# A change to a kernel

A Trainium2 kernel in raw Bass. Each change is traced through the code before it is run; then its result is given, and at the end why.

## The inputs

From the reference program:

~~~python
D_MODEL = 1024
BATCH = 1
SEQ = 256
DEPTH = 2
GRID_W = 64
CTX_LEN = 256
HEAD_DIM = 64
A_HEADS = 8
A_KV_HEADS = 2
A_GROUP = A_HEADS // A_KV_HEADS
B_HEADS = 4
C_GROUPS = 4
C_GROUP_DIM = 64
C_WIDTH = C_GROUPS * C_GROUP_DIM
POOL_WINDOWS = (2, 4, 8, 16)
NA_WIN_ROWS = 8
NA_WIN_COLS = 16
Q_BLOCK = 128
ROPE_THETA = 10000.0
AXIS_ROPE_DIM = HEAD_DIM // 2
N_BRANCHES = 3
D_FF = 2816
N_EXPERTS = 8
TOP_K = 2
D_FF_EXPERT = 3584
N_DENSE_LAYERS = (DEPTH + 1) // 2
N_MOE_LAYERS = DEPTH // 2
EPS = 1e-6
A_Q = A_HEADS * HEAD_DIM
A_KV = A_KV_HEADS * HEAD_DIM
B_W = B_HEADS * HEAD_DIM
IN_SPLITS = (A_Q, A_KV, A_KV, B_W, B_W, B_W, C_WIDTH, N_BRANCHES * D_MODEL)
IN_COLS = sum(IN_SPLITS)
kernel_name = "hybrid_parallel_gqa_natten_pool_moe_diffusion"
_drawn_inputs = setup_inputs
def setup_inputs(seed: int = 0) -> dict:
    key = jax.random.key(seed)
    ks = jax.random.split(key, 32)
    f32 = jnp.float32
    D = D_MODEL
    def nrm(k, shape, scale):
        return jax.random.normal(k, shape, f32) * scale
    return {
        "x": nrm(ks[0], (BATCH, SEQ, D), 1.0),
        "c": nrm(ks[1], (BATCH, D), 1.0),
        "ctx": nrm(ks[2], (BATCH, CTX_LEN, D), 1.0),
        "c_ctx": nrm(ks[3], (D,), 1.0),
        "w_mod": nrm(ks[4], (DEPTH, D, 6 * D), 0.5 * D ** -0.5),
        "b_mod": nrm(ks[5], (DEPTH, 6 * D), 0.02),
        "norm1_g": 1.0 + nrm(ks[6], (DEPTH, D), 0.02),
        "norm2_g": 1.0 + nrm(ks[7], (DEPTH, D), 0.02),
        "w_in": nrm(ks[8], (DEPTH, D, IN_COLS), D ** -0.5),
        "q_norm_g": 1.0 + nrm(ks[9], (DEPTH, HEAD_DIM), 0.02),
        "k_norm_g": 1.0 + nrm(ks[10], (DEPTH, HEAD_DIM), 0.02),
        "na_rel_bias": nrm(ks[11], (DEPTH, B_HEADS, 2 * NA_WIN_ROWS - 1, 2 * NA_WIN_COLS - 1), 0.5),
        "pool_w": nrm(ks[12], (DEPTH, C_GROUPS, C_GROUP_DIM, C_GROUP_DIM), C_GROUP_DIM ** -0.5),
        "pool_scale": 1.0 + nrm(ks[13], (DEPTH, C_WIDTH), 0.1),
        "w_branch_a": nrm(ks[14], (DEPTH, A_Q, D), A_Q ** -0.5),
        "w_branch_b": nrm(ks[15], (DEPTH, B_W, D), B_W ** -0.5),
        "w_branch_c": nrm(ks[16], (DEPTH, C_WIDTH, D), C_WIDTH ** -0.5),
        "w_out": nrm(ks[17], (DEPTH, D, D), D ** -0.5),
        "ffn_w1": nrm(ks[18], (N_DENSE_LAYERS, D, D_FF), D ** -0.5),
        "ffn_w3": nrm(ks[19], (N_DENSE_LAYERS, D, D_FF), D ** -0.5),
        "ffn_w2": nrm(ks[20], (N_DENSE_LAYERS, D_FF, D), D_FF ** -0.5),
        "router_w": nrm(ks[21], (N_MOE_LAYERS, D, N_EXPERTS), D ** -0.5),
        "router_b": nrm(ks[22], (N_MOE_LAYERS, N_EXPERTS), 0.01),
        "moe_w1": nrm(ks[23], (N_MOE_LAYERS, N_EXPERTS, D, D_FF_EXPERT), D ** -0.5),
        "moe_w3": nrm(ks[24], (N_MOE_LAYERS, N_EXPERTS, D, D_FF_EXPERT), D ** -0.5),
        "moe_w2": nrm(ks[25], (N_MOE_LAYERS, N_EXPERTS, D_FF_EXPERT, D), D_FF_EXPERT ** -0.5),
        "final_g": 1.0 + nrm(ks[26], (D,), 0.02),
    }
def setup_inputs(seed=0):
    import zlib
    import numpy as np
    out = dict(_drawn_inputs(seed))
    spreads = {}
    factors = {'norm1_g': 7.039,
     'norm2_g': 3.814,
     'q_norm_g': 8.0,
     'k_norm_g': 8.0,
     'na_rel_bias': 5.724,
     'router_b': 4.63,
     'final_g': 2.79}
    for name, (base, spread) in spreads.items():
        noise = np.random.default_rng([zlib.crc32(name.encode()), seed]).standard_normal(out[name].shape)
        drawn = base * np.exp(spread * noise) if base else spread * noise
        out[name] = __import__('jax').numpy.asarray(drawn.astype(out[name].dtype))
    for name, factor in factors.items():
        out[name] = (out[name] * factor).astype(out[name].dtype)
    return out
~~~

## The kernel

This version passes the check below. Parts that the changes do not touch are left out, as marked.

~~~python
from contextlib import ExitStack
import numpy as np
import concourse.bass as bass
from concourse import mybir
F32 = mybir.dt.float32
F32R = mybir.dt.float32r
I32 = mybir.dt.int32
ALU = mybir.AluOpType
ACT = mybir.ActivationFunctionType
AX = mybir.AxisListType.X
P = 128
D = 1024
DC = D // P
S = 256
T = 2 * S
CTX, LAT = 0, 1
DEPTH = 2
HD = 64
GRID_W = 64
# ... lines 20 to 30 left out
RING = 3
MOE_RING = 7
# ... lines 33 to 49 left out
for _name, _n in (("final", DC), ("cond", 2 * DC), ("rw", DC * N_EXPERTS), ("rb", N_EXPERTS)):
    VEC_COLS[_name] = (_at, _at + _n)
    _at += _n
# ... lines 53 to 59 stand in the diff
def is_split(slab):
    return slab[0] == "in" and slab[1] == 0 or slab[0] in ("w1", "w3", "w2")
def schedule():
    slabs, fills = [], []
    def mod(n):
        slabs.append(("mod", n))
        fills.append(("mod", n))
        if n % 4 == 3:
# ... lines 68 to 88 stand in the diff
        for u in range(len(units)):
            if u + 2 < len(units):
                fills.extend(("score", layer, u + 2, q) for q in range(2 if units[u + 2][2] == LAT else 1))
            if layer == 0:
                mod(MOD_IN_ATTENTION[u])
        fills.extend(("pool", layer, p) for p in range(2))
        fills.extend(("poolw", layer, p) for p in range(2))
        for j in range(4):
# ... lines 97 to 99 left out
            fills.extend(("proj", layer, j, b, m) for b in range(3) for m in range(2))
        for j in range(4):
            slabs.append(("out", layer, j))
            fills.extend(("out", layer, j, m) for m in range(2))
        norm((layer, 2))
        if layer == 0:
# ... lines 106 to 112 stand in the diff
                for j in range(4):
                    slabs.append(("w2", part, j))
                    fills.extend(("down", part, j, m) for m in range(2))
                    if later:
                        mod(later.pop(0))
            assert not later
# ... lines 119 to 124 left out
def last_fill(slab):
# ... lines 126 to 128 left out
    if kind == "in":
        _, layer, s = slab
# ... lines 131 to 151 left out
def build(nc, a):
    with ExitStack() as ctx:
        base = -(-nc.sbuf_base // 32) * 32
        def at(name, kb, shape, dt=F32):
            return nc.alloc_sbuf_tensor_at(name, shape, dt, offset=base + -(-int(kb * 1024) // 32) * 32)
        def sem(name):
            return ctx.enter_context(nc.semaphore(name))
# ... lines 159 to 164 left out
        QK = at("QK", 72, [P, 5, T])
# ... lines 166 to 176 left out
        XT = at("XT", 116, [P, DC, T])
        H_HI = at("H_HI", 132, [P, DC, T], F32R)
        H = at("H", 132, [P, DC, T])
        BIAS = at("BIAS", 148, [P, 2, 4, S])
# ... lines 181 to 186 stand in the diff
        H_NEW = at("H_NEW", 168, [P, 4, T])
        PW = at("PW", 188, [P, 2, P])
        CONST = at("CONST", 189, [P, N_CONST])
        VEC = at("VEC", 195, [P, N_VEC])
        kb = 195 + N_VEC * 4 / 1024
        small = {}
# ... lines 193 to 224 left out
        def const(name, p0=0, p1=P):
            lo, hi = CONST_COLS[name]
            return CONST[p0:p1, lo:hi]
# ... lines 228 to 230 left out
        ident, ones, eps = const("ident"), const("ones"), const("eps")
        MOD = [small["mod0"], small["mod1"]]
        def mod_vec(layer, part, chunk, stream):
            col = (part * DC + chunk) * 2 + (1 - stream)
# ... lines 235 to 238 left out
        consts_in, vecs_in, x_in, pool_in = sem("consts_in"), sem("vecs_in"), sem("x_in"), sem("pool_in")
        slab_in = [sem(f"slab_in{i}") for i in range(RING)]
# ... lines 241 to 245 left out
        free = [sem(f"free{i}") for i in range(BANKS)]
        cond_ready, cond_zeroed = sem("cond_ready"), sem("cond_zeroed")
        dve_seq = sem("dve_seq")
# ... lines 249 to 262 stand in the diff
        pw_in = [sem(f"pw_in{l}") for l in L]
        nm_ready = [sem(f"nm_ready{l}") for l in L]
        p_ready = [sem(f"p_ready{l}") for l in L]
        turned_full = [sem(f"turned_full{l}") for l in L]
        turned_out_act = [sem(f"turned_out_act{l}") for l in L]
        turned_out_dve = [sem(f"turned_out_dve{l}") for l in L]
        pv_full = [sem(f"pv_full{l}") for l in L]
        y_ready = [sem(f"y_ready{l}") for l in L]
# ... lines 271 to 273 left out
        moe_in = [sem(f"moe_in{i}") for i in range(MOE_RING)]
# ... lines 275 to 284 left out
        def acc(key):
            return bank[FILLS[key] % BANKS]
        def wait_full(eng, key):
            n = FILLS[key]
            eng.wait_ge(full[n % BANKS], n // BANKS + 1)
        def wait_taken(eng, key):
            n = FILLS[key]
            eng.wait_ge(free[n % BANKS], n // BANKS + 1)
        def freed(key):
            return free[FILLS[key] % BANKS]
        def slab_size(key):
            return PART_CHUNKS[key[1]] * 256 if key[0] == "w2" else SLAB
        def x_range(layer):
            return (0, T) if layer == 0 else (S, T)
# ... lines 299 to 302 left out
        def wait_expert_slab(eng, k, i):
            eng.wait_ge(moe_in[k % MOE_RING], i * (16 * ROUNDS) + 16 * (k // MOE_RING + 1))
# ... lines 305 to 313 left out
        down = [bank[2], bank[3]]
# ... lines 315 to 334 left out
        def _(sp):
            def slab_source(key):
# ... lines 337 to 345 left out
                _, part, i = key
# ... lines 347 to 349 left out
            def load_slab(n, key):
                if n >= RING:
                    before = order[n - RING]
                    if is_split(before):
                        sp.wait_ge(lo_ready, SPLITS[before] + 1)
                    else:
                        wait_full(sp, last_fill(before))
                dst = ring[n % RING].rearrange("p k n -> p (k n)")[:, 0:slab_size(key)]
                sp.dma_start(dst, slab_source(key)).then_inc(slab_in[n % RING], 16)
            order = list(SLABS)
            sp.dma_start(VEC[:], a["vecs"]).then_inc(vecs_in, 16)
            for n in range(2):
                load_slab(n, order[n])
            sp.dma_start(XT[:].rearrange("p k n -> p (k n)"), a["xt"]).then_inc(x_in, 16)
            sp.dma_start(CONST[:], a["consts"]).then_inc(consts_in, 16)
            for n in range(2, len(order)):
                load_slab(n, order[n])
            def expert_load(k, e):
                kind, g = EXPERT_SLABS[k][:2]
                if kind == "up":
                    src, row, n = a["moe_up"], g * 2 * P + EXPERT_SLABS[k][2] * P, GROUPS * 2 * P
                else:
                    src, row, n = a["moe_w2"], g * P, GROUPS * P
                sp.dma_start(moe_slab[k % MOE_RING][:].rearrange("p k n -> p (k n)"),
                             src[bass.ds(e * n + row, P), :]).then_inc(moe_in[k % MOE_RING], 16)
            def expert_head(e):
                for k in range(MOE_RING):
                    expert_load(k, e)
            def wait_split(k, i):
                sp.wait_ge(moe_lo_dve, i * N_EXPERT_SLABS + k + 1)
                sp.wait_ge(moe_lo_pool, i * N_EXPERT_SLABS + k + 1)
            def expert_rest(e, i):
                for k in range(MOE_RING, N_EXPERT_SLABS):
# ... lines 383 to 389 stand in the diff
                    wait_split(N_EXPERT_SLABS - MOE_RING + k, e)
                    expert_load(k, e + 1)
            expert_rest(N_EXPERTS - 1, N_EXPERTS - 1)
            def overflow(e, i, again):
                expert_head(e)
                expert_rest(e, i)
            overflow_steps(sp, overflow, lambda: [sp.sem_inc(s, 16 * ROUNDS) for s in moe_in])
            sp.wait_ge(out_ready, DC)
            sp.dma_start(a["out"], OUT[:].rearrange("p k n -> p (k n)")).then_inc(out_done, 16)
            sp.wait_ge(out_done, 16)
        @block.gpsimd
        def _(pool):
            pool.dma_start(POOL[:].rearrange("p a g n -> p (a g n)"), a["pool_mat"]).then_inc(pool_in, 16)
            lo_of = iter(SPLITS)
            def low_part():
# ... lines 405 to 408 left out
                pool.wait_ge(slab_in[SLABS[key] % RING], 16 * (SLABS[key] // RING + 1))
# ... lines 410 to 457 left out
        def _(pe):
# ... lines 459 to 465 left out
            def slab(key):
# ... lines 467 to 471 left out
                pe.wait_ge(slab_in[n % RING], 16 * (n // RING + 1))
                return (ring[n % RING],)
            mm = nc.tensor.matmul
# ... lines 475 to 494 left out
            def mod(n):
                (w,), out, q = slab(("mod", n)), fill(("mod", n)), n % 4
                filled(chain(out[32 * q:32 * q + 32, 0:256],
                             [(small["cond"][:, 32 * k:32 * k + 32], w[:, k, :]) for k in range(DC)]), ("mod", n))
                if q == 3:
                    key = ("turned_mod", n // 4)
                    out = fill(key)
                    for back in range(4):
                        wait_taken(pe, ("mod", n - back))
                    for m in range(2):
                        ins = nc.tensor.transpose(out[:, P * m:P * m + P], small["modrow"][:, P * m:P * m + P], ident)
                    filled(ins, key)
# ... lines 507 to 519 stand in the diff
                for t in range(tiles):
# ... lines 521 to 526 stand in the diff
                ALL = slice(None)
                h = h_of(layer)
                def h_chunk(k):
# ... lines 530 to 556 left out
                if layer == 0:
                    for m in range(2):
                        by_token(("av", m), w, (2 * m, 2 * m + 1), 0, 256)
                else:
                    by_token(("av", 0), w, range(4), P, 2 * P)
# ... lines 562 to 588 stand in the diff
                        pe.wait_ge(qk_rrms[layer], 1)
                    for t in range(tq if j < 4 else 4):
                        col = 2 * (j * tq + t)
                        for g in range(2):
                            ins = mm(out[HD * g:HD * g + HD, P * t:P * t + P],
# ... lines 594 to 599 stand in the diff
                    c = lat_col(layer) if j < 4 else S
                    ins = mm(out[:, 0:S], const("perm"), QK[:, j, c:c + S], start=True, stop=True)
                    filled(ins, ("rope", layer, j))
# ... lines 603 to 607 left out
            def attention(layer):
                units = attention_units(layer)
                c_lat = lat_col(layer)
                def scores(u):
                    branch, h, stream = units[u]
                    q, p0, k, _, _ = place(branch, h)
                    col = c_lat if stream == LAT else 0
# ... lines 615 to 631 left out
                def turn(u):
# ... lines 633 to 637 left out
                    tiles = 4 if stream == LAT else 2
# ... lines 639 to 644 left out
                def values(u):
                    branch, h, stream = units[u]
                    _, p0, _, vcol, _ = place(branch, h)
# ... lines 648 to 654 left out
                    tiles = 4 if stream == LAT else 2
# ... lines 656 to 669 left out
            def pooling(layer):
# ... lines 671 to 683 left out
                nq = S * len(streams_of(layer))
# ... lines 685 to 690 left out
            def merge(layer):
                lo, hi = x_range(layer)
                nq = hi - lo
# ... lines 694 to 713 left out
            def out_proj(layer):
                nq = S * len(streams_of(layer))
# ... lines 716 to 723 left out
            def feed_forward():
                later = list(MOD_IN_FFN)
# ... lines 726 to 778 left out
            def expert(e, i, again=0):
# ... lines 780 to 829 left out
                for n in range(4):
# ... lines 831 to 836 left out
                    for c in range(2):
                        col = P * (2 * n + c)
# ... lines 839 to 843 left out
            pe.wait_ge(consts_in, 16)
            for n in MOD_AT_START:
                mod(n)
# ... lines 847 to 853 stand in the diff
                out_proj(layer)
                if layer == 0:
                    norm((0, 2), 0, T)
                    feed_forward()
                else:
                    norm((1, 2), S, T)
# ... lines 860 to 865 left out
            def skip():
                for s, n in ((gathered, 2), (weights_turned, 1), (slab_used, N_EXPERT_SLABS), (ge_turned, GROUPS),
                             (scattered, 4)):
# ... lines 869 to 880 stand in the diff
                ins = mm(out[:, P * t:P * t + P], small["rrms"][:, t:t + 1].to_broadcast([P, P]), ident,
                         start=True, stop=True)
            ins.then_inc(tmp_ready["final"], 1)
        @block.scalar
        def _(act):
            af = nc.scalar.activation
            hi_of = iter(SPLITS)
            def high_part():
                key = next(hi_of)
                n = SPLITS[key]
                act.wait_ge(slab_in[SLABS[key] % RING], 16 * (SLABS[key] // RING + 1))
                if n >= 2:
                    wait_full(act, last_fill(list(SPLITS)[n - 2]))
# ... lines 894 to 911 stand in the diff
                    .then_inc(freed(("stat", key)), 1)
                part = 0 if w == 1 else 3
                scale = small["scale1" if w == 1 else "scale2"]
                if w == 1:
                    act.wait_ge(scale_ready, 2 * layer + 1)
                else:
                    act.wait_ge(scale_ready, 2 * layer + 2)
                def h_rounded(c):
                    act.wait_ge(h_ready[key], 2 * (c + 1))
                    af(H_HI[:, c, :], H_NEW[:, c % 4, :], ACT.Copy).then_inc(h_hi_ready[key], 1)
                for c in range(DC):
                    act.wait_ge(tmp_ready[key], c + 1)
                    if layer == 0 and c >= 4:
                        act.wait_ge(h_lo_ready[key], c - 3)
                    dst = H_NEW[:, c % 4, :] if layer == 0 else H[:, c, :]
                    for n, stream in enumerate((CTX, LAT) if lo == 0 else (LAT,)):
                        col = 2 * c + (1 - stream)
                        af(dst[:, S * stream:S * stream + S], TMP[:, c % 2, S * n:S * n + S], ACT.Identity,
                           scale=scale[:, col:col + 1], bias=mod_vec(layer, part, c, stream))\
                            .then_inc(h_ready[key], 1)
                    if layer == 0 and c:
                        h_rounded(c - 1)
                if layer == 0:
                    h_rounded(DC - 1)
# ... lines 936 to 956 stand in the diff
                    af(V[:, 2 * m:2 * m + 2, P:384], acc(key)[:].rearrange("p (t n) -> p t n", t=2), ACT.Copy)\
                        .then_inc(freed(key), 1)
                for m in (range(2) if layer == 0 else (1,)):
                    key = ("in", layer, ("u", m))
# ... lines 961 to 979 stand in the diff
                    stream = units[u][2]
                    act.wait_ge(nm_ready[layer], u + 1)
                    if u >= 2:
                        act.wait_ge(turned_full[layer], u - 1)
                    for t in range(2):
                        col = 2 * u + t
# ... lines 986 to 993 left out
                        if stream == LAT or t == 1:
                            ins.then_inc(freed(key), 1)
# ... lines 996 to 1003 left out
                def result(u):
# ... lines 1005 to 1007 left out
                    col = lat_col(layer) if stream == LAT else 0
# ... lines 1009 to 1022 left out
            def pooling(layer):
                nq = S * len(streams_of(layer))
# ... lines 1025 to 1034 left out
            def merge(layer):
                nq = S * len(streams_of(layer))
# ... lines 1037 to 1068 left out
            def expert(e, i, again=0):
                def high(key):
# ... lines 1071 to 1074 left out
                    af(moe_hi[k % MOE_SPLIT][:], moe_slab[k % MOE_RING][:], ACT.Copy).then_inc(moe_hi_ready, 1)
# ... lines 1076 to 1087 left out
                af(SCATTER[:], wt_bank[0:SLOTS, 0:S], ACT.Copy).then_inc(scatter_ready, 1)
                for g in range(GROUPS):
# ... lines 1090 to 1096 left out
                    af(SE[:, g % 2, :], up[g % 2][0:SLOTS, 0:256], ACT.Silu).then_inc(se_ready, 1)
# ... lines 1098 to 1101 left out
                high(("down", GROUPS - 1))
                turned_hidden(GROUPS - 1)
                wait_slab_used(act, N_EXPERT_SLABS - 1, i)
                af(YTOK[:, 512:1024], down[1][0:SLOTS, :], ACT.Copy).then_inc(ytok_act, 1)
            act.wait_ge(vecs_in, 16)
            act.wait_ge(cond_zeroed, 1)
# ... lines 1108 to 1130 stand in the diff
                expert(e, e)
            def skip():
                for s, n in ((moe_hi_ready, N_EXPERT_SLABS), (he_ready, 2), (scatter_ready, 1), (se_ready, GROUPS),
# ... lines 1134 to 1144 stand in the diff
        def _(dve):
            v = nc.vector
            seq = [0]
# ... lines 1148 to 1151 left out
            def mod(n):
                rows = slice(32 * (n % 4), 32 * (n % 4) + 32)
                wait_full(dve, ("mod", n))
                v.tensor_copy(small["modrow"][rows, :], acc(("mod", n))[rows, 0:256]).then_inc(freed(("mod", n)), 1)
                if n % 4 < 3:
                    return
                key = ("turned_mod", n // 4)
                wait_full(dve, key)
                layer, g = divmod(n // 4, 6)
                lo = VEC_COLS["bmod", layer][0] + 8 * g
                src = acc(key)[:, 0:2 * P].rearrange("p (m q r) -> p q m r", m=2, q=4)[:, :, :, 0:2]
                b = VEC[:, lo:lo + 8].rearrange("p (q m) -> p q m", q=4).unsqueeze(3).to_broadcast([P, 4, 2, 2])
                v.tensor_tensor(MOD[layer][:, 16 * g:16 * g + 16].rearrange("p (q m r) -> p q m r", q=4, m=2),
                                src, b, ALU.add).then_inc(freed(key), 1)
            def scale(layer, w):
                wait_taken(dve, ("turned_mod", 6 * layer + (1 if w == 1 else 4)))
                part = 1 if w == 1 else 4
                lo = VEC_COLS[f"g{w}", layer][0]
                g = VEC[:, lo:lo + DC].unsqueeze(2).to_broadcast([P, DC, 2])
                v.scalar_tensor_tensor(
                    small[f"scale{w}"][:].rearrange("p (a b) -> p a b", b=2),
                    MOD[layer][:, 16 * part:16 * part + 16].rearrange("p (a b) -> p a b", b=2),
                    1.0, g, ALU.add, ALU.mult).then_inc(scale_ready, 1)
            def norm(key, lo, hi):
                tiles = (hi - lo) // P
                n = FILLS["stat", key]
                dve.wait_ge(free[n % BANKS], n // BANKS + 1)
# ... lines 1179 to 1191 stand in the diff
                    key = ("in", layer, ("q", j) if j < 4 else ("k", 0))
                    n = hi - lo if j < 4 else T
                    wait_full(dve, key)
                    v.tensor_copy(QK[:, j, 0:n], acc(key)[:, 0:n]).then_inc(freed(key), 1)
                for m in range(2 - layer):
                    key = ("in", layer, ("av", m))
                    wait_full(dve, key)
                    if layer == 0:
                        v.tensor_copy(V[:, 2 * m:2 * m + 2, 0:P],
                                      acc(key)[:].rearrange("p (t n) -> p t n", t=2)[:, :, P:2 * P])\
                            .then_inc(freed(key), 1)
                    else:
                        v.tensor_copy(V[:, :, 0:P], acc(key)[:].rearrange("p (t n) -> p t n", t=4))\
                            .then_inc(freed(key), 1)
            def bias(layer):
# ... lines 1207 to 1212 left out
            def qk_norm(layer):
                lo, hi = x_range(layer)
                tq = 4 if layer == 0 else 2
                cols = 2 * (4 * tq + 4)
                q_lo, k_lo = VEC_COLS["gq", layer][0], VEC_COLS["gk", layer][0]
                link(v.tensor_scalar(small["gq8"][:], VEC[:, q_lo:q_lo + 1], HD ** -0.5, None, ALU.mult))
                wait_taken(dve, ("qkstat", layer))
                v.reciprocal(small["qkr"][:, 0:cols], small["qks"][:, 0:cols]).then_inc(qk_rrms[layer], 1)
                for j in range(5):
                    key = ("qkb", layer, j)
                    n = hi - lo if j < 4 else T
                    gain = small["gq8"][:, 0:1] if j < 4 else VEC[:, k_lo:k_lo + 1]
                    wait_full(dve, key)
                    v.scalar_tensor_tensor(QK[:, j, 0:n], QK[:, j, 0:n], gain, acc(key)[:, 0:n], ALU.mult, ALU.mult)\
                        .then_inc(freed(key), 1)
                for j in range(5):
                    key = ("rope", layer, j)
                    c = lat_col(layer) if j < 4 else S
                    x = QK[:, j, c:c + S]
                    wait_full(dve, key)
                    v.tensor_tensor(small["t1"][:], acc(key)[:, 0:S], const("sin"), ALU.mult).then_inc(freed(key), 1)
                    n = FILLS[key]
                    link(v.tensor_tensor(x, x, const("cos"), ALU.mult))
                    dve.wait_ge(free[n % BANKS], n // BANKS + 1)
                    v.tensor_tensor(x, x, small["t1"][:], ALU.add).then_inc(qk_ready[layer], 1)
                    dve.wait_ge(qk_ready[layer], j + 1)
            def attention(layer):
                units = attention_units(layer)
                def maxima(u):
                    branch, h, stream = units[u]
                    for t in range(2):
                        col = 2 * u + t
# ... lines 1245 to 1285 left out
            def merge(layer):
                nq = S * len(streams_of(layer))
                for j in range(4):
                    for b in range(3):
                        for m in range(2):
# ... lines 1291 to 1295 left out
                            if b == 0:
                                v.tensor_tensor(dst, g, acc(key)[:, 0:nq], ALU.mult).then_inc(freed(key), 1)
                            else:
                                link(v.tensor_tensor(TMP[:, m, 0:nq], g, acc(key)[:, 0:nq], ALU.mult))
                                wait_taken(dve, ("proj", layer, j, b - 1, m))
                                v.tensor_tensor(dst, dst, TMP[:, m, 0:nq], ALU.add).then_inc(freed(key), 1)
            def residual(layer, part, key, c):
                streams = streams_of(layer)
                wait_full(dve, key)
                for n, stream in enumerate(streams):
                    x = XT[:, c, S * stream:S * stream + S]
                    ins = v.scalar_tensor_tensor(x, acc(key)[:, S * n:S * n + S], mod_vec(layer, part, c, stream), x,
# ... lines 1308 to 1314 stand in the diff
                        for m in range(2):
                            k1, k3 = ("w1", part, s, m), ("w3", part, s, m)
                            wait_taken(dve, k1)
                            wait_full(dve, k3)
                            if q >= 4:
                                dve.wait_ge(hid_lo_ready, q - 3)
                            v.tensor_tensor(HID[:, q % 4, :], SILU[:, m, :], acc(k3)[:], ALU.mult)\
                                .then_inc(freed(k3), 1)
# ... lines 1323 to 1333 stand in the diff
                lg = R1
                link(v.tensor_tensor(lg[:], acc(("logit",))[:, 0:16].rearrange("p (t e) -> p t e", t=2), rb, ALU.add))
                dve.sem_inc(freed(("logit",)), 1)
# ... lines 1337 to 1348 left out
                for i in range(4):
# ... lines 1350 to 1352 left out
                    v.tensor_copy(HTOK[:, t, 512 * half:512 * half + 512], acc(key)[:]).then_inc(freed(key), 1)
# ... lines 1354 to 1364 left out
                dve.sem_inc(freed(("prefix",)), 1)
# ... lines 1366 to 1368 left out
            def expert(e, i, again=0):
# ... lines 1370 to 1408 left out
                v.tensor_copy(YTOK[:, 0:512], down[0][0:SLOTS, :]).then_inc(ytok_dve, 1)
                for n in range(4):
                    dve.wait_ge(scattered, 4 * i + n + 1)
                    for c in range(2):
                        x = XT[:, 2 * n + c, S:T]
# ... lines 1414 to 1420 stand in the diff
            for layer in L:
                scale(layer, 1)
                norm((layer, 1), 0, T)
                in_proj(layer)
                bias(layer)
# ... lines 1426 to 1433 stand in the diff
                if layer == 0:
                    feed_forward()
# ... lines 1436 to 1438 left out
            def skip():
                for s, n in ((onehot_ready, 1), (moe_lo_dve, N_EXPERT_SLABS), (he_lo_ready, 2), (gt_ready, GROUPS),
# ... lines 1441 to 1446 stand in the diff
            lo = VEC_COLS["final"][0]
            for c in range(DC):
                v.scalar_tensor_tensor(OUT[:, c, :], XT[:, c, S:T], VEC[:, lo + c:lo + c + 1], bank[1][:, 0:S],
                                       ALU.mult, ALU.mult).then_inc(out_ready, 1)
def constants():
    c = np.zeros((P, N_CONST), np.float32)
    def put(name, value):
        lo, hi = CONST_COLS[name]
# ... lines 1455 to 1471 left out
    col = p % GRID_W
# ... lines 1473 to 1487 left out
def slabs(w):
# ... lines 1489 to 1495 left out
def layout(x, c, ctx, c_ctx, w_mod, b_mod, norm1_g, norm2_g, w_in, q_norm_g, k_norm_g, na_rel_bias, pool_w,
# ... lines 1497 to 1500 left out
    cols = (heads[:, None] * HD + np.arange(HD)).reshape(-1)
# ... lines 1502 to 1509 left out
    for part, n in enumerate(PART_CHUNKS):
# ... lines 1511 to 1520 left out
        lo, hi = VEC_COLS[name]
# ... lines 1522 to 1559 left out
~~~

## The check

Each version is built for the chip and then run in the instruction-level simulator with its race detector on. The run must end, and the outputs must be finite and agree with the reference within bounds. A version can fail by a data race, a semaphore race, a deadlock, NaN or inf, wrong values, a read of memory that it has not written, or a refusal by the build. The simulator fills memory that was never written with NaN and refuses most reads of bytes that still belong to an earlier tile.

## Change 1, to the kernel above

~~~diff
--- before.py
+++ after.py
@@ -53,7 +53,8 @@
 N_VEC = _at
 W_IN_Q = (0, 1)
 W_IN_KV, W_IN_BQ, W_IN_BK, W_IN_BV, W_IN_U, W_IN_GATE = 2, 3, 4, 5, 6, 7
-MOD_AT_START, MOD_IN_ATTENTION, MOD_IN_FFN = range(8), range(8, 32), range(32, 48)
+MOD_AT_START, MOD_IN_ATTENTION, MOD_IN_FFN = range(8), range(8, 32), range(34, 42)
+MOD_IN_NORM = {(0, 1): (), (0, 2): (32, 33), (1, 1): (42, 43), (1, 2): (44, 45, 46, 47)}
 def attention_units(layer):
     streams = (LAT, CTX) if layer == 0 else (LAT,)
     return [(b, h, s) for b, n in (("A", 8), ("B", 4)) for s in streams for h in range(n)]
@@ -68,21 +69,24 @@
             fills.append(("turned_mod", n // 4))
     def norm(key):
         fills.extend([("stat", key), ("bcast", key)])
+        if key == (0, 2):
+            slabs.extend([("w1", 0, 0), ("w3", 0, 0)])
+        for n in MOD_IN_NORM[key]:
+            mod(n)
     for n in MOD_AT_START:
         mod(n)
     for layer in range(DEPTH):
         norm((layer, 1))
         for s in range(7):
             slabs.append(("in", layer, s))
-        names = [("q", j) for j in range(4)] + [("k", 0), ("av", 0), ("bq", 0), ("bq", 1), ("bk", 0), ("bk", 1),
-                                                ("bv", 0), ("bv", 1)]
-        if layer == 0:
-            names.insert(names.index(("av", 0)) + 1, ("av", 1))
-        names += [("u", 0), ("u", 1)] if layer == 0 else [("u", 1)]
-        fills.extend(("in", layer, n) for n in names)
+        names = [("q", j) for j in range(4)] + [("k", 0)] + [("av", m) for m in range(2 - layer)]
+        fills.extend(("in", layer, n) for n in names + [("bq", 0), ("bq", 1)])
         fills.append(("qkstat", layer))
+        fills.extend(("in", layer, n) for n in [("bk", 0), ("bk", 1)])
         fills.extend(("qkb", layer, j) for j in range(5))
+        fills.extend(("in", layer, n) for n in [("bv", 0), ("bv", 1)])
         fills.extend(("rope", layer, j) for j in range(5))
+        fills.extend(("in", layer, ("u", m)) for m in range(layer, 2))
         units = attention_units(layer)
         for u in range(2):
             fills.extend(("score", layer, u, q) for q in range(2 if units[u][2] == LAT else 1))
@@ -106,7 +110,8 @@
             later = list(MOD_IN_FFN)
             for part, n in enumerate(PART_CHUNKS):
                 for s in range(n // 2):
-                    slabs.extend([("w1", part, s), ("w3", part, s)])
+                    if (part, s) != (0, 0):
+                        slabs.extend([("w1", part, s), ("w3", part, s)])
                     fills.extend([("w1", part, s, 0), ("w1", part, s, 1), ("w3", part, s, 0), ("w3", part, s, 1)])
                     if later:
                         mod(later.pop(0))
@@ -181,6 +186,8 @@
         POOL = at("POOL", 156, [P, 2, 4, S])
         PR = at("PR", 164, [P, 2, 2, T])
         PT = at("PT", 172, [P, 2, 4, S])
+        QK_SQ = at("QK_SQ", 164, [P, 5, T])
+        SQ_SUM = at("SQ_SUM", 176, [P, T])
         SQ = at("SQ", 180, [P, 2, T])
         TMP = at("TMP", 184, [P, 2, T])
         DT = at("DT", 164, [P, 2, T])
@@ -249,14 +256,13 @@
         L = range(DEPTH)
         norms = [(0, 1), (0, 2), (1, 1), (1, 2), "final"]
         sq_ready = {k: sem(f"sq_ready{i}") for i, k in enumerate(norms)}
-        sq_used = {k: sem(f"sq_used{i}") for i, k in enumerate(norms)}
-        final_rms = sem("final_rms")
+        sq_summed = {k: sem(f"sq_summed{i}") for i, k in enumerate(norms)}
+        stat_ready, final_rms = sem("stat_ready"), sem("final_rms")
         rrms_ready = {k: sem(f"rrms_ready{i}") for i, k in enumerate(norms)}
         tmp_ready = {k: sem(f"tmp_ready{i}") for i, k in enumerate(norms)}
         h_ready = {k: sem(f"h_ready{i}") for i, k in enumerate(norms)}
         scale_ready = sem("scale_ready")
         qk_sq = [sem(f"qk_sq{l}") for l in L]
-        qk_sq_used = [sem(f"qk_sq_used{l}") for l in L]
         qk_rrms = [sem(f"qk_rrms{l}") for l in L]
         qk_ready = [sem(f"qk_ready{l}") for l in L]
         bias_in, bias_ready = [sem(f"bias_in{l}") for l in L], [sem(f"bias_ready{l}") for l in L]
@@ -383,7 +389,11 @@
                     wait_split(k - MOE_RING, i)
                     expert_load(k, e)
             wait_full(sp, ("out", 1, 3, 1))
-            expert_head(0)
+            for k in range(RING, MOE_RING):
+                expert_load(k, 0)
+            wait_full(sp, ("mod", 47))
+            for k in range(RING):
+                expert_load(k, 0)
             with sp.Fori(0, N_EXPERTS - 1) as e:
                 expert_rest(e, e)
                 for k in range(MOE_RING):
@@ -507,13 +517,9 @@
             def norm(key, lo, hi):
                 tiles = (hi - lo) // P
                 out = fill(("stat", key))
-                for c in range(DC):
-                    pe.wait_ge(sq_ready[key], c + 1)
-                    for t in range(tiles):
-                        ins = mm(out[:, t:t + 1], SQ[:, c % 2, P * t:P * t + P], ones[:, 0:1],
-                                 start=c == 0 and t == 0, stop=c == DC - 1, skip_group_check=True)
-                    if c < DC - 1:
-                        ins.then_inc(sq_used[key], 1)
+                pe.wait_ge(sq_summed[key], DC - 1)
+                for t in range(tiles):
+                    ins = mm(out[:, t:t + 1], SQ_SUM[:, P * t:P * t + P], ones[:, 0:1], start=True, stop=True)
                 filled(ins, ("stat", key))
                 out = fill(("bcast", key))
                 pe.wait_ge(rrms_ready[key], 1)
@@ -521,6 +527,8 @@
                     ins = mm(out[:, P * t:P * t + P], small["rrms"][:, t:t + 1].to_broadcast([P, P]), ident,
                              start=True, stop=True)
                 filled(ins, ("bcast", key))
+                for n in MOD_IN_NORM[key]:
+                    mod(n)
             def in_proj(layer):
                 lo, hi = x_range(layer)
                 first = [True]
@@ -562,27 +570,30 @@
                 w = slab(("in", layer, W_IN_BQ))
                 for m in range(2):
                     by_feature(("bq", m), w, m, lo, hi)
+                qk_stat(layer)
                 w = slab(("in", layer, W_IN_BK))
                 for m in range(2):
                     by_feature(("bk", m), w, m, 0, T)
+                qk_bcast(layer)
                 w = slab(("in", layer, W_IN_BV))
                 for m in range(2):
                     by_token(("bv", m), w, (2 * m, 2 * m + 1), 0, 256)
+                rope(layer)
                 w = slab(("in", layer, W_IN_U))
                 for m in (range(2) if layer == 0 else (1,)):
                     by_token(("u", m), w, (2 * m, 2 * m + 1), 0, 256)
-            def qk_norm(layer):
+            def qk_stat(layer):
                 tq = 4 if layer == 0 else 2
                 out = fill(("qkstat", layer))
                 for j in range(5):
                     pe.wait_ge(qk_sq[layer], j + 1)
                     for t in range(tq if j < 4 else 4):
                         col = 2 * (j * tq + t)
-                        ins = mm(out[:, col:col + 2], SQ[:, j % 2, P * t:P * t + P], const("blk2"),
+                        ins = mm(out[:, col:col + 2], QK_SQ[:, j, P * t:P * t + P], const("blk2"),
                                  start=True, stop=True)
-                    if j < 4:
-                        ins.then_inc(qk_sq_used[layer], 1)
                 filled(ins, ("qkstat", layer))
+            def qk_bcast(layer):
+                tq = 4 if layer == 0 else 2
                 for j in range(5):
                     out = fill(("qkb", layer, j))
                     if j == 0:
@@ -594,6 +605,7 @@
                                      small["qkr"][:, col + g:col + g + 1].to_broadcast([P, HD]), ident,
                                      start=True, stop=True)
                     filled(ins, ("qkb", layer, j))
+            def rope(layer):
                 for j in range(5):
                     out = fill(("rope", layer, j))
                     wait_taken(pe, ("qkb", layer, j))
@@ -847,7 +859,6 @@
             for layer in L:
                 norm((layer, 1), 0, T)
                 in_proj(layer)
-                qk_norm(layer)
                 attention(layer)
                 pooling(layer)
                 merge(layer)
@@ -869,12 +880,10 @@
                     pe.sem_inc(s, n)
             overflow_steps(pe, expert, skip)
             out = up[0]
-            for c in range(DC):
-                pe.wait_ge(sq_ready["final"], c + 1)
-                for t in range(2):
-                    ins = mm(out[:, t:t + 1], SQ[:, c % 2, P * t:P * t + P], ones[:, 0:1],
-                             start=c == 0 and t == 0, stop=c == DC - 1, skip_group_check=True)
-                ins.then_inc(sq_used["final"], 1)
+            pe.wait_ge(sq_summed["final"], DC - 1)
+            for t in range(2):
+                ins = mm(out[:, t:t + 1], SQ_SUM[:, P * t:P * t + P], ones[:, 0:1], start=True, stop=True)
+            ins.then_inc(stat_ready, 1)
             out = up[1]
             pe.wait_ge(rrms_ready["final"], 1)
             for t in range(2):
@@ -894,18 +903,14 @@
                 raw, hi = (t[:].rearrange("p k n -> p (k n)")[:, 0:slab_size(key)]
                            for t in (ring[SLABS[key] % RING], w_hi[n % 2]))
                 af(hi, raw, ACT.Copy).then_inc(hi_ready, 1)
-            def squares(key, lo, hi, src_ready):
-                src_ready()
-                for c in range(DC):
-                    if key == (0, 1) and c == 2:
-                        for _ in range(2):
-                            high_part()
+            def squares(key, lo, hi, chunks, src_ready):
+                for c in chunks:
+                    src_ready(c)
                     if c >= 2:
-                        act.wait_ge(sq_used[key], c - 1)
+                        act.wait_ge(sq_summed[key], max(1, c - 2))
                     af(SQ[:, c % 2, 0:hi - lo], XT[:, c, lo:hi], ACT.Square).then_inc(sq_ready[key], 1)
-            def norm(key, lo, hi, src_ready):
+            def norm(key, lo, hi):
                 layer, w = key
-                squares(key, lo, hi, src_ready)
                 wait_full(act, ("stat", key))
                 tiles = (hi - lo) // P
                 af(small["rms"][:, 0:tiles], acc(("stat", key))[:, 0:tiles], ACT.Sqrt, scale=1.0 / D, bias=eps)\
@@ -936,21 +941,36 @@
             def in_proj(layer):
                 lo, hi = x_range(layer)
                 nq = hi - lo
-                if layer == 0:
-                    for _ in range(3):
+                tq = 4 if layer == 0 else 2
+                def square(j):
+                    wait_taken(act, ("in", layer, ("q", j) if j < 4 else ("k", 0)))
+                    n = nq if j < 4 else T
+                    af(QK_SQ[:, j, 0:n], QK[:, j, 0:n], ACT.Square).then_inc(qk_sq[layer], 1)
+                def next_slab():
+                    if layer == 0:
                         high_part()
+                next_slab()
+                square(0)
+                square(1)
+                next_slab()
+                square(2)
+                square(3)
+                next_slab()
+                square(4)
                 for m in range(2):
                     key = ("in", layer, ("bq", m))
                     wait_full(act, key)
                     af(BQ[:, m, 0:nq], acc(key)[:, 0:nq], ACT.Copy, scale=HD ** -0.5).then_inc(freed(key), 1)
-                if layer == 0:
-                    high_part()
+                next_slab()
+                wait_full(act, ("qkstat", layer))
+                cols = 2 * (4 * tq + 4)
+                af(small["qks"][:, 0:cols], acc(("qkstat", layer))[:, 0:cols], ACT.Sqrt, scale=1.0 / HD, bias=eps)\
+                    .then_inc(freed(("qkstat", layer)), 1)
                 for m in range(2):
                     key = ("in", layer, ("bk", m))
                     wait_full(act, key)
                     af(BK[:, m, :], acc(key)[:], ACT.Copy).then_inc(freed(key), 1)
-                if layer == 0:
-                    high_part()
+                next_slab()
                 for m in range(2):
                     key = ("in", layer, ("bv", m))
                     wait_full(act, key)
@@ -961,19 +981,6 @@
                     wait_full(act, key)
                     af(U[:, 2 * m:2 * m + 2, :], acc(key)[:].rearrange("p (t n) -> p t n", t=2), ACT.Copy)\
                         .then_inc(freed(key), 1)
-            def qk_norm(layer):
-                lo, hi = x_range(layer)
-                tq = 4 if layer == 0 else 2
-                for j in range(5):
-                    wait_taken(act, ("in", layer, ("q", j) if j < 4 else ("k", 0)))
-                    if j >= 2:
-                        act.wait_ge(qk_sq_used[layer], j - 1)
-                    n = hi - lo if j < 4 else T
-                    af(SQ[:, j % 2, 0:n], QK[:, j, 0:n], ACT.Square).then_inc(qk_sq[layer], 1)
-                wait_full(act, ("qkstat", layer))
-                cols = 2 * (4 * tq + 4)
-                af(small["qks"][:, 0:cols], acc(("qkstat", layer))[:, 0:cols], ACT.Sqrt, scale=1.0 / HD, bias=eps)\
-                    .then_inc(freed(("qkstat", layer)), 1)
             def attention(layer):
                 units = attention_units(layer)
                 def exps(u):
@@ -1108,23 +1115,29 @@
             af(small["cond"][:].rearrange("p (k n) -> p k n", n=32)[:, :, 0:2],
                vec("cond").rearrange("p (k n) -> p k n", n=2), ACT.Silu).then_inc(cond_ready, 1)
             act.wait_ge(consts_in, 16)
+            squares((0, 1), 0, T, range(DC), lambda c: act.wait_ge(x_in, 16))
+            for _ in range(2):
+                high_part()
             for layer in L:
-                if layer == 0:
-                    norm((0, 1), 0, T, lambda: act.wait_ge(x_in, 16))
-                else:
-                    norm((1, 1), 0, T, lambda: wait_taken(act, ("down", 2, 3, 1)))
+                norm((layer, 1), 0, T)
                 in_proj(layer)
-                qk_norm(layer)
                 attention(layer)
                 pooling(layer)
                 merge(layer)
                 lo, hi = x_range(layer)
+                def out_added(c):
+                    wait_taken(act, ("out", layer, c // 2, c % 2))
+                squares((layer, 2), lo, hi, range(0, 4), out_added)
                 if layer == 0:
-                    for _ in range(2):
-                        high_part()
-                norm((layer, 2), lo, hi, lambda: wait_taken(act, ("out", layer, 3, 1)))
+                    high_part()
+                squares((layer, 2), lo, hi, range(4, 6), out_added)
+                if layer == 0:
+                    high_part()
+                squares((layer, 2), lo, hi, range(6, 8), out_added)
+                norm((layer, 2), lo, hi)
                 if layer == 0:
                     feed_forward()
+                    squares((1, 1), 0, T, range(DC), lambda c: wait_taken(act, ("down", 2, c // 2, c % 2)))
             act.wait_ge(routed, 1)
             af(EX[:], R1[:], ACT.Exp).then_inc(ex_ready, 1)
             with act.Fori(0, N_EXPERTS) as e:
@@ -1134,11 +1147,8 @@
                              (ge_hi_ready, GROUPS), (ytok_act, 1)):
                     act.sem_inc(s, n)
             overflow_steps(act, expert, skip)
-            for c in range(DC):
-                if c >= 2:
-                    act.wait_ge(sq_used["final"], c - 1)
-                af(SQ[:, c % 2, 0:S], XT[:, c, S:T], ACT.Square).then_inc(sq_ready["final"], 1)
-            act.wait_ge(sq_used["final"], DC)
+            squares("final", S, T, range(DC), lambda c: None)
+            act.wait_ge(stat_ready, 1)
             af(small["rms"][:, 0:2], bank[0][:, 0:2], ACT.Sqrt, scale=1.0 / D, bias=eps)\
                 .then_inc(final_rms, 1)
         @block.vector
@@ -1179,13 +1189,34 @@
                 v.reciprocal(small["rrms"][:, 0:tiles], small["rms"][:, 0:tiles]).then_inc(rrms_ready[key], 1)
                 wait_full(dve, ("bcast", key))
                 streams = 2 if lo == 0 else 1
+                mods = list(MOD_IN_NORM[key])
                 for c in range(DC):
                     if c >= 2:
                         dve.wait_ge(h_ready[key], streams * (c - 1))
                     v.tensor_tensor(TMP[:, c % 2, 0:hi - lo], XT[:, c, lo:hi], acc(("bcast", key))[:, 0:hi - lo],
                                     ALU.mult).then_inc(tmp_ready[key], 1)
+                    if c in (3, 6) and mods:
+                        mod(mods.pop(0))
                 dve.wait_ge(tmp_ready[key], DC)
                 dve.sem_inc(freed(("bcast", key)), 1)
+                for n in mods:
+                    mod(n)
+            def sum_squares(key, lo, hi, c):
+                dve.wait_ge(sq_ready[key], c + 1)
+                n = hi - lo
+                if c > 1:
+                    dve.wait_ge(sq_summed[key], c - 1)
+                v.tensor_tensor(SQ_SUM[:, 0:n], SQ[:, 0, 0:n] if c == 1 else SQ_SUM[:, 0:n], SQ[:, c % 2, 0:n], ALU.add)\
+                    .then_inc(sq_summed[key], 1)
+            def residuals(layer, part, keys, norm_key):
+                for c, key in enumerate(keys):
+                    residual(layer, part, key, c)
+                    if norm_key and c >= 2:
+                        sum_squares(norm_key, *x_range(layer), c - 1)
+                    if c % 2 and later and norm_key != (layer, 2):
+                        mod(later.pop(0))
+                if norm_key:
+                    sum_squares(norm_key, *x_range(layer), DC - 1)
             def in_proj(layer):
                 lo, hi = x_range(layer)
                 for j in range(5):
@@ -1308,7 +1339,6 @@
                                                  ALU.mult, ALU.add)
                 ins.then_inc(freed(key), 1)
             def feed_forward():
-                later = list(MOD_IN_FFN)
                 q = 0
                 for part, n in enumerate(PART_CHUNKS):
                     for s in range(n // 2):
@@ -1323,11 +1353,7 @@
                             q += 1
                         if later:
                             mod(later.pop(0))
-                    for j in range(4):
-                        for m in range(2):
-                            residual(0, 5, ("down", part, j, m), 2 * j + m)
-                        if later:
-                            mod(later.pop(0))
+                    residuals(0, 5, [("down", part, c // 2, c % 2) for c in range(DC)], (1, 1) if part == 2 else None)
             def route():
                 wait_full(dve, ("logit",))
                 rb = vec("rb").unsqueeze(1).to_broadcast([P, 2, 8])
@@ -1414,7 +1440,10 @@
                         ins = v.scalar_tensor_tensor(x, gath[n % 2][:, S * c:S * c + S],
                                                      mod_vec(1, 5, 2 * n + c, LAT), x, ALU.mult, ALU.add)
                     ins.then_inc(x_added, 1)
+            later = list(MOD_IN_FFN)
             v.memset(small["cond"][:], 0.0).then_inc(cond_zeroed, 1)
+            for c in range(1, DC):
+                sum_squares((0, 1), 0, T, c)
             dve.wait_ge(vecs_in, 16)
             for n in MOD_AT_START:
                 mod(n)
@@ -1426,8 +1455,7 @@
                 qk_norm(layer)
                 attention(layer)
                 merge(layer)
-                for c in range(DC):
-                    residual(layer, 2, ("out", layer, c // 2, c % 2), c)
+                residuals(layer, 2, [("out", layer, c // 2, c % 2) for c in range(DC)], (layer, 2))
                 scale(layer, 2)
                 lo, hi = x_range(layer)
                 norm((layer, 2), lo, hi)
@@ -1441,6 +1469,8 @@
                              (ge_lo_ready, GROUPS), (ytok_dve, 1), (x_added, 4)):
                     dve.sem_inc(s, n)
             overflow_steps(dve, expert, skip)
+            for c in range(1, DC):
+                sum_squares("final", S, T, c)
             dve.wait_ge(final_rms, 1)
             v.reciprocal(small["rrms"][:, 0:2], small["rms"][:, 0:2]).then_inc(rrms_ready["final"], 1)
             dve.wait_ge(tmp_ready["final"], 1)
~~~

### Trace

1. Hunks in order.
 - Constants: `MOD_IN_FFN` becomes 34..41; `MOD_IN_NORM` takes 32,33 / 42,43 / 44..47.
 - `schedule`: w1/w3 (0,0) slabs go ahead of mods 32,33; `in` fills are reordered around `qkstat`, `qkb`, `rope`.
 - Buffers: `QK_SQ` at 164 KB, `SQ_SUM` at 176 KB.
 - Semaphores: `sq_summed`, `stat_ready` replace `sq_used`, `qk_sq_used`.
 - SP: expert slabs 3..6 first, slabs 0..2 after `("mod", 47)`.
 - PE: one stat matmul per tile from `SQ_SUM`; mods after bcast; `qk_norm` split in three.
 - ACT: `squares` by chunk, qk squares inside `in_proj`.
 - DVE: `sum_squares`, `residuals`, mods inside `norm`, shared `later`.

2. Does the two-slot `SQ` hold? ACT writes slot c%2 after `sq_summed >= max(1, c - 2)`. Sum 1 reads both slots and gives 1. c=2 and c=3 need 1; c=4 overwrites slot 0, read by sum 2, and waits 2; c=7 waits 5, the count after sum 5, last reader of slot 1. Exact. DVE sum c waits `sq_ready >= c+1`, and for c>1 `sq_summed >= c-1`, which orders its own read of `SQ_SUM`. Seven increments; PE waits `DC - 1` = 7.

3. Is `SQ` or `SQ_SUM` reused safely by the next norm? ACT passes `wait_full("stat")` before another key's squares, so all sums were complete. DVE passes `rrms_ready`'s path and `wait_full("bcast")`, behind PE's stat read. The first trip (c=1) reads only `SQ`, so no unwritten byte of `SQ_SUM` is read.

4. Bytes. `QK_SQ` is 5·512·4 = 10 KB, 164..174; `SQ_SUM` 176..178; `SQ` 180..184; `H_NEW` 168..176; `PR` 164..172; `PT` 172..180. Does square(2) hit `H_NEW` slot 0 while chunk 4 is being lowered? It waits for q0 to be taken, behind a matmul over all eight chunks; the low-operand waits in that matmul are in unprinted lines. `PR` follows ACT's wait for `qkstat`. `PT` against `SQ_SUM`: sums for (layer,2) follow residuals on out fills, which follow all value matmuls. Where `moe_slab` lies is not printed, so its distance from 176 KB cannot be tested.

5. Residual chain. At c=2 DVE runs residual 2, then sum 1; ACT square 1 waits only for out fill 1 taken. At c=4 sum 3 needs square 3, which ACT issues before the first `high_part`. That `high_part` needs slab w1, loaded once ("out",0,1,1) is full; w3 needs out slab 2 full. No loop. Last trip: residual 7, sum 6, then sum 7. `x_range(layer)` gives (0,T) for (0,2) and (1,1), and (S,T) for (1,2), the same as ACT.

6. Start-up: DVE now sums (0,1) before the first mods. ACT needs `cond_zeroed` (memset issued first), `vecs_in`, `consts_in`, `x_in`. SP issues all those loads before slab 3, the first that waits on PE. PE's mods simply queue; no cycle.

7. Layer 0 `in_proj` order. ACT: high 2, sq 0,1, high 3, sq 2,3, high 4, sq 4, bq, high 5, qkstat, bk, high 6, bv. High 4 waits for the KV slab's last fill (av1), high 5 for bq1, high 6 for bk1. PE runs q, k, av, bq, stat, bk, qkb, bv, rope, u. PE's stat needs sq 4, which needs av1 and the BK slab. qkb needs DVE's reciprocal, hence ACT's `qkstat`, hence bq1. Everything points backward.

8. Banks, counting bq0 as 0: bq1 1, qkstat 2, bk 3,4, qkb 5..9, bv 10,11, rope 12..16, u 17,18. qkb3 (8) reuses bk0's bank, rope0 reuses qkb2's, u0 reuses rope0's; each former user is released by an earlier trip on ACT or DVE. The fill order equals PE's order.

9. Mods in norm. Around (1,1): downs 0..7, stat 8, bcast 9, mods 10,11, turned 12, which reuses position 7, released in `residuals`. (1,2): mods 10..13, turned 14, reusing 9. At c=6 DVE does mod 43, frees its bank, then waits for the transpose; PE needs just that release. `modrow` is not overwritten before `wait_full(turned)`.

10. Can mod 33 stall norm (0,2)? Its ring slot was w1(0,0)'s, so SP waits `lo_ready` from gpsimd. DVE blocks at c=6 on mod 33, so chunk 7 is not produced until gpsimd has lowered w1. ACT does both high parts before its norm. If gpsimd lowers w1 before its h chunks, it closes; its order is in lines left out and unchanged. Mod 32 sits in out slab 3's slot and needs no lowering. Nothing printed shows a cycle.

11. Mod counts: eight FFN mods, consumed after each s and each j by schedule and DVE. `residuals(…, None)` pops at odd c, matching j; `(layer, 2)` blocks pops in out projection. Values are timely: group 8 is complete at mod 35, group 10 in norm (1,1) before `scale(1,2)`, group 11 before the experts.

12. Expert loads: slabs 3..6 start at the old point; slabs 0..2 wait for mod 47 full, after which PE has consumed every ring slab. Whether `moe_slab` 0..2 are exactly the ring's aliases is not printed.

13. Final norm: PE waits seven sums, which imply all squares, a superset of the old wait. ACT waits `stat_ready` before bank 0. Stat matmuls each write a distinct column with `start=True`. The Trainium skill says clearing affects bits, not data, so earlier columns survive.

14. Operands: the added sums are fp32 SBUF adds on Vector, the stats SBUF operands into PSUM; both legal.

15. No fault follows from the printed lines. The riskiest new access is ACT's rewriting of `SQ` against DVE's sum, closed by `act.wait_ge(sq_summed[key], max(1, c - 2))`. The remaining doubt is gpsimd's order around mod 33 and unseen addresses. The forecast is a pass.

Verdict before the run: it passes the check (chance of passing: 77 in 100).

### Result

The version passed the check.

## Why change 1 passed

A near version deadlocked:

~~~text
DeadlockException: Deadlock detected!
simulate(): machine quiescent with 21 timeline(s) still parked — deadlock:
  Core 0: ACT waits for SP, SP waits for PE, PE waits for DVE, DVE waits for ACT.
  The program has branches, so an instruction said to be still to come may never run.
  Core 0: ACT is stuck at I-11127 (EventSemaphore, just before kernel.py:902): slab_in2 (Sem106) is 320 and must be >= 336. SP I-271 (DMACopy, kernel.py:361) would add 16, but SP is stuck at it; 24 more instructions would add to it.
[cut]
~~~

From that version to this one:

~~~diff
--- before.py
+++ after.py
@@ -70,4 +70,6 @@
     def norm(key):
         fills.extend([("stat", key), ("bcast", key)])
+        if key == (0, 2):
+            slabs.extend([("w1", 0, 0), ("w3", 0, 0)])
         for n in MOD_IN_NORM[key]:
             mod(n)
@@ -109,5 +111,6 @@
             for part, n in enumerate(PART_CHUNKS):
                 for s in range(n // 2):
-                    slabs.extend([("w1", part, s), ("w3", part, s)])
+                    if (part, s) != (0, 0):
+                        slabs.extend([("w1", part, s), ("w3", part, s)])
                     fills.extend([("w1", part, s, 0), ("w1", part, s, 1), ("w3", part, s, 0), ("w3", part, s, 1)])
                     if later:
~~~

The place where it could most easily have broken is the slab order around norm (0, 2). ACT interleaves two `high_part()` calls, for w1 and w3 of part 0, with `squares((layer, 2), ...)`, before `norm`. PE runs `mod(n)` for 32 and 33 only after the bcast of that norm. The line that keeps it right is `slabs.extend([("w1", 0, 0), ("w3", 0, 0)])`, placed before those mods. With RING = 3 the order is out 0..3, w1, w3, mod 32, mod 33, so w1 waits for out slab 1 and w3 for out slab 2, both consumed without this norm.

In the near version the order was out 0..3, mod 32, mod 33, w1, w3. There w3 takes mod 32's slot, and `wait_full(sp, last_fill(before))` waits for mod 32. The message's cycle fits: ACT waits for SP (`slab_in2` at 320, 336 needed, likely w3), SP for PE (mod 32), PE for DVE (`sq_summed`), and DVE for ACT (squares 6 and 7, queued behind the stuck `high_part()`).

The rule comes from the code: a slab's load waits for the user of the slab three places earlier, and an engine's queue is in order. The pass settles the simulator only; a chip was not run.

The trace in hindsight. The forecast was right. Step 5 decided it: w1 after `("out",0,1,1)`, w3 after out slab 2. Recounting the order gives the same slots, and step 10's slots for mods 32 and 33 also hold. Step 5 did not name the slab order as the guard, and step 15 put the greatest risk at `SQ`, whose counts do hold.

False: step 4, "It waits for q0 to be taken": square(2) waits for `("q", 2)`; the q0 wait belongs to square(0), earlier on the same queue, so the conclusion stands.

Steps 4, 10 and 12 rested partly on left-out lines (addresses, gpsimd's order, ring aliases); so did steps 8 and 9, since `BANKS` is not printed. The pass settles the doubts on gpsimd's order and the addresses for the simulator.

To carry over. When work such as prefetched weight slabs shares a small ring with slabs consumed later by another engine, list the load order and check, for each load, that the user of the slab one ring length earlier does not depend on the engine now waiting for this load.
